# A change to a kernel

A Trainium2 kernel in Tile. Each change is traced through the code before it is run; then its result is given, and at the end why.

## The inputs

From the reference program:

~~~python
D_MODEL = 1024
BATCH = 1
SEQ = 512
DEPTH = 1
DEC_BATCH = 1
DEC_SEQ = 32
PAST_LEN = 1024
CHUNK = 64
D_HEAD = 64
H_A = 6
H_B = 6
H_M = 4
D_A = H_A * D_HEAD
D_B = H_B * D_HEAD
D_M = H_M * D_HEAD
D_MIX = D_A + D_B + D_M
A_LEFT_CHUNKS = 8
A_WINDOW = A_LEFT_CHUNKS * CHUNK
REL_CLIP = 256
H_IDX = 8
D_IDX = 32
TOPK_MAX = 256
N_MEM = 256
Q_BLOCK = 128
ROPE_THETA = 10000.0
EPS = 1e-6
ATTN_SCALE = D_HEAD ** -0.5
COL_SIZES = (D_A, D_A, D_A, D_A, D_B, D_B, D_B, D_B, D_M, D_M, H_IDX * D_IDX, D_IDX, H_IDX)
IN_COLS = sum(COL_SIZES)
kernel_name = 'hymba_chunk_band_dsa_memory_step'
_drawn_inputs = setup_inputs
def setup_inputs(seed: int = 0) -> dict:
    key = jax.random.key(seed)
    ks = jax.random.split(key, 18)
    nrm = lambda k, shape, scale=1.0: jax.random.normal(k, shape, jnp.float32) * scale
    a_rows = min(A_WINDOW, PAST_LEN)
    return {
        'x_prompt': nrm(ks[0], (BATCH, SEQ, D_MODEL)),
        'x_sample': nrm(ks[1], (DEC_BATCH, DEC_SEQ, D_MODEL)),
        'mem_prompt': nrm(ks[2], (BATCH, N_MEM, D_MODEL)),
        'cache_a_k': nrm(ks[3], (DEPTH, DEC_BATCH, a_rows, H_A, D_HEAD)),
        'cache_a_v': nrm(ks[4], (DEPTH, DEC_BATCH, a_rows, H_A, D_HEAD)),
        'cache_b_k': nrm(ks[5], (DEPTH, DEC_BATCH, PAST_LEN, H_B, D_HEAD)),
        'cache_b_v': nrm(ks[6], (DEPTH, DEC_BATCH, PAST_LEN, H_B, D_HEAD)),
        'cache_b_kidx': nrm(ks[7], (DEPTH, DEC_BATCH, PAST_LEN, D_IDX)),
        'cache_mem_k': nrm(ks[8], (DEPTH, DEC_BATCH, N_MEM, H_M, D_HEAD)),
        'cache_mem_v': nrm(ks[9], (DEPTH, DEC_BATCH, N_MEM, H_M, D_HEAD)),
        'norm_mix_g': 1.0 + nrm(ks[10], (DEPTH, D_MODEL), 0.02),
        'w_in': nrm(ks[11], (DEPTH, D_MODEL, IN_COLS), D_MODEL ** -0.5),
        'rel_bias_a': nrm(ks[12], (DEPTH, H_A, 2 * REL_CLIP + 1), 0.1),
        'norm_mem_g': 1.0 + nrm(ks[13], (DEPTH, D_MODEL), 0.02),
        'w_mem_kv': nrm(ks[14], (DEPTH, D_MODEL, 2 * D_M), D_MODEL ** -0.5),
        'w_out': nrm(ks[15], (DEPTH, D_MIX, D_MODEL), D_MIX ** -0.5),
        'norm_final_g': 1.0 + nrm(ks[16], (D_MODEL,), 0.02),
    }
def setup_inputs(seed=0):
    import zlib
    import numpy as np
    out = dict(_drawn_inputs(seed))
    spreads = {}
    factors = {'cache_a_k': 2.917,
     'norm_mix_g': 2.881,
     'rel_bias_a': 8.0,
     'norm_mem_g': 2.729,
     'norm_final_g': 2.857}
    for name, (base, spread) in spreads.items():
        noise = np.random.default_rng([zlib.crc32(name.encode()), seed]).standard_normal(out[name].shape)
        drawn = base * np.exp(spread * noise) if base else spread * noise
        out[name] = __import__('jax').numpy.asarray(drawn.astype(out[name].dtype))
    for name, factor in factors.items():
        out[name] = (out[name] * factor).astype(out[name].dtype)
    return out
~~~

## The kernel

This version passes the check below. Parts that the changes do not touch are left out, as marked.

~~~python
import heapq
from collections import deque
from contextlib import ExitStack
import concourse.bass as bass
import concourse.tile as tile
from concourse import mybir
from concourse.masks import make_identity
from concourse._compat import with_exitstack
F32 = mybir.dt.float32
F32R = mybir.dt.float32r
BF16 = mybir.dt.bfloat16
AF = mybir.ActivationFunctionType
# ... lines 13 to 15 left out
P = 128
# ... lines 17 to 19 left out
D = 1024
# ... lines 21 to 23 left out
NT = S // P
# ... lines 25 to 40 left out
class Op:
# ... lines 42 to 44 left out
        self.after = {}
    def enter(self, last):
        last.update(self.after)
# ... lines 48 to 65 left out
class Line:
    def __init__(self):
# ... lines 68 to 71 left out
        self.last = self.base.copy()
# ... lines 73 to 82 left out
    def cost(self, eng, op, outs, ins, kw):
# ... lines 84 to 104 left out
        if eng == "DVE":
            if op == "tensor_scalar" and chip and outs[0].dtype == F32 and "accum_out" not in kw:
                return 0.13 + n / 1920.0
            return (0.13 if op == "scalar_tensor_tensor" and chip else 0.07) + n / 960.0
        if eng == "ACT":
            t = 0.05 + 0.045 * bool(chip) + n / 1200.0 + (0.19 if "accum_out" in kw else 0)
# ... lines 111 to 117 left out
        if n == 1:
            return 0.57 if kw.get("op") == ALU.pow else 0.22
# ... lines 120 to 183 left out
    def op(self, eng, op, outs, ins, kw):
# ... lines 185 to 203 left out
        new = Op(eng, d, share, [(o, w) for o, w in deps.items()])
        for x in outs_:
            n, b = x.tensor.name, self.box(x)
            self.writes[n] = [e for e in self.writes[n]
                              if not all(q[0] <= p[0] and p[1] <= q[1] for p, q in zip(e[0], b))] + [(b, new)]
            self.reads[n] = {k: o for k, o in self.reads[n].items()
                             if not all(q[0] <= p[0] and p[1] <= q[1] for p, q in zip(k[0], b))}
        for x in ins_:
            self.reads[x.tensor.name][self.box(x), eng] = new
        for x in outs_ + ins_:
            self.users[x.tensor.name][eng] = new
# ... lines 215 to 218 left out
        self.queue[eng].append(new)
        if share and self.queue["POOL" if eng == "DVE" else "DVE"]:
            self.last = self.base.copy()
            self.events()
        else:
            self.begin(new, self.start(new))
    def start(self, o):
        t = self.last[o.eng]
        for j, written in o.deps:
            t = max(t, j.end + (self.lag(j.eng, o.eng) if written else 0.0 if j.eng == o.eng else self.lag(None, o.eng)))
        if o.share:
            t = max(t, self.last["DVE port" if o.eng == "POOL" else "POOL port"])
        return t
    def begin(self, o, t):
        last = self.last
        o.start = t
        if o.eng == "SP":
            o.end = max(t + 1.3, last["DMA"]) + o.d
            o.after = {"SP": t + 0.45, "DMA": o.end}
        else:
            d = o.d
            if o.eng == "PE":
                (self.window, self.busy, self.over, self.slow) = last["array"]
# ... lines 242 to 248 left out
        o.enter(last)
# ... lines 250 to 252 left out
        at = dict.fromkeys(self.queue, 0)
# ... lines 254 to 272 left out
    def at(self, *tiles):
        return When(lambda: max(self.had(x) for x in tiles), self.margin)
# ... lines 275 to 305 left out
    def run(self, quanta):
        for need in quanta:
            self.beside(lambda: max(self.had(x, "PE") for x in need))
    def wait(self, cond):
        while not cond():
            yield self.soon()
class Timed:
    def __init__(self, line, name, engine):
        self.line, self.name, self.engine = line, name, engine
    def __getattr__(self, op):
        fn = getattr(self.engine, op)
        def call(*args, **kw):
            out = kw["out"] if "out" in kw else args[0]
            outs = [out] + ([kw["accum_out"]] if "accum_out" in kw else [])
            if op == "activation":
                kw = dict(kw, func=args[2])
            ins = list(args if "out" in kw else args[1:]) + [x for n, x in kw.items() if n not in ("out", "accum_out")]
# ... lines 323 to 331 left out
        self.line, self.pool = line, pool
# ... lines 333 to 346 left out
def hybrid_step(ctx: ExitStack, tc: tile.TileContext, a: dict):
    ctx.enter_context(tc.manual_schedule())
    nc = tc.nc
    line = Line()
    V, G, A, PE, DMA = (Timed(line, n, e) for n, e in (("DVE", nc.vector), ("POOL", nc.gpsimd), ("ACT", nc.scalar),
                                                       ("PE", nc.tensor), ("SP", nc.sync)))
    def pool(stack, name, side):
        return Slots(line, stack.enter_context(tc.tile_pool(name=name, bufs=1, side=side, reuse_waits="tile")))
# ... lines 355 to 400 left out
    nhalf = cp.tile([P, 1], F32, name="nhalf")
# ... lines 402 to 422 left out
    def rounded(out, in_, scale=1.0):
        A.activation(out, in_, AF.Copy, scale=scale)
# ... lines 425 to 428 left out
    def scaled(out, in_, r):
        n = out.free_size()
        if line.clk["DVE"] + n / 960.0 <= line.clk["ACT"] + n / 1200.0:
            V.tensor_scalar(out, in_, r, None, op0=ALU.mult)
        else:
            A.activation(out, in_, AF.Copy, scale=r)
# ... lines 435 to 453 left out
    NATURAL = {"i": (QI, 296), "ka": (KA, 384), "va": (VA, 384), "kb": (KB, 384), "qb": (QB, 384), "vb": (VB, 384)}
    TURNED = {"qa": QA, "ga": GA, "qm": QM, "gm": GM, "gb": GB}
    for nm in ("i",) + EARLY + LATE:
        if nm in NATURAL:
            c0, n = NATURAL[nm]
            parties.append((nm, len(w_list), n))
            w_cols(w_in, c0, c0 + n)
        elif nm in ("mk", "mv"):
            c0 = 256 * (nm == "mv")
            w_cols(w_mem, c0, c0 + 256)
        else:
            c0 = TURNED[nm[:2]] + int(nm[2]) * P
            w_cols(w_in, c0, c0 + P, 4)
    n_in = len(w_list)
    for ks in (AM, B):
        for c0 in range(0, D, 512):
            for k in ks:
                w_cols(w_out, c0, c0 + 512, 1, k, k + 1)
# ... lines 472 to 500 left out
    def w_split():
        at = {}
        for i in range(len(w_list)):
# ... lines 504 to 539 left out
            tsub(V if i in WV else G, wl, raw, f(wh))
# ... lines 541 to 560 left out
    def sample_rows(nm, n, p):
# ... lines 562 to 567 left out
        if nm[0] == "v":
            G.memset(full[T:2 * T], 0.0)
            G.memset(full[2 * T:P], 0.0)
        A.copy(out, p[0:T, 0:n])
        for q in range(1, 4):
            yield max(line.at(out) - 0.2, line.idle(V) if nm[1:] == "b" else 0)
            V.tensor_tensor(out, p[q * T:(q + 1) * T, 0:n], out, op=ALU.add)
# ... lines 575 to 579 left out
        V.tensor_scalar(out, out, rs[0:T, NT:NT + 1], None, op0=ALU.mult)
# ... lines 581 to 585 left out
    def tokens(acc, xh, xl, w, c, t, c0, c1, first, last):
        wh, wl = w
        o = acc[:, c0:c1]
        for kk in range(2):
# ... lines 590 to 592 left out
            PE.matmul(o, h, wh[:, kk, c0:c1], start=first and kk == 0, stop=False)
            PE.matmul(o, l, wh[:, kk, c0:c1], start=False, stop=False)
            PE.matmul(o, h, wl[:, kk, c0:c1], start=False, stop=last and kk == 1)
# ... lines 596 to 617 left out
    def group_t(done, then=None):
# ... lines 619 to 622 left out
        for c in range(2):
            wh, wl = w_next()
            for kk in range(4):
                k = 4 * c + kk
                yield (wh, wl, xTh[c][:, kk, :], xTl[c][:, kk, :]) + (tuple(acc) if k == 0 else ())
                for w, x, first, last in ((wh, xTh, k == 0, False), (wh, xTl, False, False), (wl, xTh, False, k == NK - 1)):
                    for j in range(2):
                        PE.matmul(acc[j][:, 0:H], w[:, kk, :], x[c][:, kk, j * H:(j + 1) * H], start=first, stop=last)
# ... lines 631 to 670 left out
    def part(h, l, raw, g):
        A.activation(h, raw, AF.Copy, scale=g)
        yield line.at(h) - 0.2
        V.scalar_tensor_tensor(l, raw, g, f(h), op0=ALU.mult, op1=ALU.subtract)
    def x_split():
        for c in range(NK // 2):
# ... lines 677 to 684 left out
            G.tensor_tensor(xF[:, k, :], t[:, :, S:N], gT[0][:, k].unsqueeze(2).broadcast_to([P, 2, T]), op=ALU.mult)
# ... lines 686 to 693 left out
    def rows_load():
# ... lines 695 to 698 left out
        if i < 2:
            t = rp.tile([P, D], F32, tag="nat", name="nat", bufs=2)
        else:
            if i > NT + 1:
                yield from line.wait(lambda: all(i in met for i in range(4)))
            t = cp.tile([P, D], F32, tag=("ka", "va", "ysS", "rank", "gate0")[i - 2], name="nat")
        DMA.dma_start(t[:n], src[r0:r0 + n, :])
        rows_in.append(t)
    def norms():
        for i in range(NT + 1 + NM // P):
# ... lines 709 to 712 left out
            junk = (rp if i <= NT else cp).tile([P, D], BF16, tag="junk" if i <= NT else "q0", name="junk")
            A.activation(junk[:n], t[:n], AF.Square, scale=D ** -0.5, accum_out=ss[:n, i:i + 1])
            yield line.at(ss[:n, i:i + 1]) - 0.2
            V.tensor_scalar(ss[:n, i:i + 1], ss[:n, i:i + 1], EPS, None, op0=ALU.add)
            G.tensor_tensor(rs[:n, i:i + 1], ss[:n, i:i + 1], nhalf[:n], op=ALU.pow)
            normed.add(i)
# ... lines 719 to 734 left out
    line.until(lambda g=x_load(): next(g, 1) == 1)
    make_identity(nc, ident)
    G.memset(nhalf, -0.5)
    A.activation(m8[:, 0:1], nhalf, AF.Copy)
# ... lines 739 to 742 left out
        fill, line.warm = line.warm, None
# ... lines 744 to 746 left out
        line.warm = fill
    line.warm = warm
# ... lines 749 to 766 left out
    G.memset(mb0, 0.0)
    G.memset(mb0[0:64, 64:128], BIG)
# ... lines 769 to 774 left out
    def load_tables(d):
# ... lines 776 to 778 left out
        def scale():
            yield from line.wait(lambda: count["scored"] > 1)
            for t in range(NT):
                yield from line.wait(lambda: t in normed)
                for nm in (f"cos{d}", f"sin{d}"):
                    x = ctab[nm][:, t, :]
                    yield line.at(x, rs[:, t:t + 1])
                    G.tensor_scalar(x, x, rs[:, t:t + 1], None, op0=ALU.mult)
                over[d, t] = True
        if d == 64:
            line.spawn(scale())
    def rope(out, src, rows, nh, d, cos, sin, eng=None):
# ... lines 791 to 796 left out
        V.tensor_tensor(o2, v2, sv, op=ALU.mult)
        V.tensor_tensor(out, src.rearrange("p (h d) -> p h d", d=d), cos.unsqueeze(1).broadcast_to([rows, nh, d]),
                        op=ALU.mult)
        (eng or least(out, V, G)).tensor_tensor(out, t1[:rows, 0:n].rearrange("p (h d) -> p h d", d=d), out, op=ALU.add)
    def rope_s(x, rows, nh, d, cos, sin):
# ... lines 802 to 808 left out
        V.tensor_tensor(t1.rearrange("p (h s d) -> p h s d", s=2, d=h2), v2, sv, op=ALU.mult)
        yield line.idle(V)
        xv = x.rearrange("p (h d) -> p h d", d=d)
        V.tensor_tensor(xv, xv, cos.unsqueeze(1).broadcast_to([rows, nh, d]), op=ALU.mult)
        yield line.idle(V)
        V.tensor_tensor(x, t1, x, op=ALU.add)
        give(p)
    ident4 = rp.tile([P, T], F32, name="ident4")
    for r in range(0, P, T):
        G.tensor_copy(ident4[r:r + T], ident[r:r + T, r:r + T])
# ... lines 819 to 821 left out
    def i_done(t, acc):
# ... lines 823 to 825 left out
        if t > 0:
            A.activation(wI[:, t, :], acc[:, 288:296], AF.Copy, scale=1.0 / 16)
# ... lines 828 to 831 left out
        G.tensor_scalar(key, key, rs[:, t:t + 1], None, op0=ALU.mult)
        if t > 0:
            r = rs[:, t:t + 1]
            G.tensor_scalar(wI[:, t, :], wI[:, t, :], r, r, op0=ALU.mult, op1=ALU.mult)
        indexed.append(t)
    gw = rp.tile([P, NK, 32], F32, name="gw")
    def key_weights():
        for c in range(NK // 2):
# ... lines 840 to 842 left out
            G.tensor_tensor(gw[:, k, :], raws[c][:, :, 256:288], gT[0][:, k].unsqueeze(2).broadcast_to([P, 2, 32]),
                            op=ALU.mult)
# ... lines 845 to 885 left out
    line.run(index_group())
    line.warm = None
# ... lines 888 to 903 left out
        rows = dst.shape[0]
# ... lines 905 to 918 left out
    def picks():
        for t in range(1, NT):
# ... lines 921 to 926 left out
            V.tensor_scalar(y, y, 0.9 * TAKEN, BIG, op0=ALU.is_gt, op1=ALU.mult)
        over["picks"] = True
    def index_prompt():
# ... lines 930 to 942 left out
        for t in range(1, NT):
# ... lines 944 to 958 left out
            for h in range(8):
# ... lines 960 to 965 left out
                if h == 0:
                    V.tensor_scalar(y, r[:, 0:n], wI[:, t, 0:1], None, op0=ALU.mult)
                else:
                    V.scalar_tensor_tensor(y, r[:, 0:n], wI[:, t, h:h + 1], y, op0=ALU.mult, op1=ALU.add)
# ... lines 970 to 972 left out
    def index_sample():
# ... lines 974 to 984 left out
        for h in range(8):
            V.tensor_scalar(wsel[T * (h % 4):T * (h % 4 + 1), h // 4, :, :],
                            ident[0:T, 0:T].unsqueeze(1).broadcast_to([T, 4, T]), wS[:, h:h + 1], None, op0=ALU.mult)
# ... lines 988 to 1046 left out
    def sample_choice():
# ... lines 1048 to 1050 left out
        G.iota(dig, pattern=[[0, 1]], base=0, channel_multiplier=1)
        V.tensor_scalar(dig, dig, 5, None, op0=ALU.logical_shift_right)
        V.memset(dig[0:T], 1)
        G.memset(over4, 0.0)
        for r in range(T, P, T):
            G.tensor_copy(over4[r:r + T], ident[r:r + T, r:r + T].unsqueeze(1).broadcast_to([T, 4, T]))
        V.memset(bf["min"], float(NKS - 2 * TOPK_S) + 0.5)
        def passed(of, bias, least_):
            yield line.at(bias)
            A.activation(junkS, of, AF.Sign, bias=bias, accum_out=s_)
# ... lines 1061 to 1070 left out
        V.tensor_scalar(neg, dig, 30, None, op0=ALU.logical_shift_left)
        flips(neg)
        V.tensor_scalar(neg, neg, flp, None, op0=ALU.bitwise_xor)
        for b in range(30, -1, -2):
            p = yield from passed(ysS, f(neg), bf["min"])
            V.tensor_scalar(ok, p[:, 0:1], 0.5, 1.5, op0=ALU.mult, op1=ALU.add)
            give(p)
            new = thr[b // 2 % 2]
            if b == 30:
                V.tensor_scalar(nxt, ok, 30, None, op0=ALU.logical_shift_left)
                flips(nxt)
                V.tensor_scalar(new, nxt, flp, None, op0=ALU.bitwise_xor)
            else:
                V.tensor_scalar(new, ok, b, old, op0=ALU.logical_shift_left, op1=ALU.bitwise_xor)
            old = new
            if b:
                V.tensor_scalar(neg, dig, b - 2, old, op0=ALU.logical_shift_left, op1=ALU.bitwise_xor)
# ... lines 1088 to 1091 left out
        V.tensor_scalar(t, f(old), -1.0, None, op0=ALU.mult)
        V.scalar_tensor_tensor(m, t, -1.0, t, op0=ALU.mult, op1=ALU.max)
        V.scalar_tensor_tensor(t, m, 1.1754944e-38, t, op0=ALU.is_ge, op1=ALU.mult)
        yield line.idle(V)
        V.tensor_scalar(junkS, ysS, t, None, op0=ALU.is_gt, op1=ALU.add, accum_out=c)
        for i in range(2):
            yield line.idle(V)
            ys = ysS[:, i * HS:(i + 1) * HS]
            V.tensor_scalar(work, ys, t, 3e38, op0=ALU.is_le, op1=ALU.mult)
            yield line.idle(V)
            V.tensor_tensor_reduce(work, in0=work, in1=ys, scale=1.0, scalar=3e38, op0=ALU.add, op1=ALU.min,
                                   accum_out=(m, tr_)[i])
        V.tensor_tensor(m, m, tr_, op=ALU.min)
        V.tensor_scalar(c, c, float(TOPK_S), 1.0, op0=ALU.is_ge, op1=ALU.subtract)
        V.scalar_tensor_tensor(m, c, 3.4e38, m, op0=ALU.mult, op1=ALU.add)
        V.tensor_tensor(t, t, m, op=ALU.max)
        yield line.idle(V)
        V.tensor_scalar(junkS, ysS, t, None, op0=ALU.is_gt, op1=ALU.add, accum_out=c)
        V.tensor_scalar(need, c, -1.0, TOPK_S + 0.5, op0=ALU.mult, op1=ALU.add)
        V.tensor_scalar(junkS, ysS, t, None, op0=ALU.is_equal)
        yield line.idle(V)
        V.tensor_tensor_scan(rank, junkS, junkS, 0.0, op0=ALU.add, op1=ALU.max)
        yield line.idle(V)
        V.scalar_tensor_tensor(rank, rank, need, junkS, op0=ALU.is_lt, op1=ALU.mult)
        yield line.idle(V)
        V.tensor_scalar(ysS, ysS, t, BIG, op0=ALU.is_le, op1=ALU.mult)
        yield line.idle(V)
        V.scalar_tensor_tensor(ysS, rank, 0.5, ysS, op0=ALU.is_lt, op1=ALU.mult)
# ... lines 1120 to 1135 left out
    def gate(nm):
        m, i = "abm".index(nm[1]), int(nm[2])
        def rest(g):
# ... lines 1139 to 1142 left out
            A.activation(t, g, AF.Tanh, scale=0.5)
            yield line.at(t) - 0.2
            if least(g, V, G) is V:
                V.scalar_tensor_tensor(g, t, 1.0, g, op0=ALU.add, op1=ALU.mult)
            else:
                G.tensor_tensor(t, t, g, op=ALU.mult)
                G.tensor_tensor(g, t, g, op=ALU.add)
# ... lines 1150 to 1152 left out
            if left[m, i] == 0:
                gated.add((m, i))
            if left[m] == 0:
                gated.add(m)
        def done(sl, p):
            g = gates[m][:, i, sl]
            V.tensor_tensor(g, p, rb[:, sl], op=ALU.mult)
# ... lines 1160 to 1162 left out
    def queries(nm):
        qT, i = queried["abm".index(nm[1])], int(nm[2])
        def done(sl, p):
            V.scalar_tensor_tensor(qT[:, i, sl], p, -0.125, rb[:, sl], op0=ALU.mult, op1=ALU.mult)
# ... lines 1167 to 1175 left out
    def projections(order):
        nonlocal ka, va
        for nm in order:
# ... lines 1179 to 1187 left out
            if nm[0] == "g":
                line.run(gate(nm))
            elif nm[0] == "q" and nm != "qb":
                line.until(lambda: "rb" in over)
                line.run(queries(nm))
            elif nm[0] == "m":
                line.run(memory(nm, mk if nm == "mk" else mv, f"new_mem_{nm[1]}_p"))
            else:
# ... lines 1196 to 1200 left out
                line.run(project(nm, natural[nm], None if nm == "qb" else of + "_p", of + "_s"))
    def sample(mix, nh, nb, kt, cv, qT, kn, vn, pts, zin):
# ... lines 1203 to 1219 left out
        for g0 in range(0, nh, 4):
# ... lines 1221 to 1226 left out
            if mix == 0:
                V.tensor_scalar(z[0:rows], z[0:rows], -1.0, None, op0=ALU.mult)
# ... lines 1229 to 1240 left out
            for sc, (k0, n) in zip(scs, cuts):
                if mix != 2:
                    V.tensor_tensor_reduce(z[0:rows, k0:k0 + n], in0=sc[0:rows, 0:n], in1=z[0:rows, k0:k0 + n],
                                           scale=1.0, scalar=3e38, op0=ALU.add,
                                           op1=ALU.min, accum_out=st[0:rows, np_:np_ + 1])
# ... lines 1246 to 1253 left out
            A.activation(z[0:rows, 0:nk], src[0:rows, 0:nk], AF.Exp, scale=-1.0, bias=st[0:rows, 4:5],
                         accum_out=st[0:rows, 5:6])
# ... lines 1256 to 1259 left out
            V.tensor_scalar(z[0:rows, 0:nk], z[0:rows, 0:nk], st[0:rows, 6:7], None, op0=ALU.mult)
            yield line.sure(z)
            blocks = []
            for k0 in range(0, nk, 512):
# ... lines 1264 to 1274 left out
                else:
                    G.memset(pt[T:2 * T, 0:rows], 0.0)
                    G.memset(pt[2 * T:P, 0:rows], 0.0)
# ... lines 1278 to 1306 left out
            for e, r in enumerate(HEADS):
                V.scalar_tensor_tensor(ov[r, m0:m1, :], p[r, n * e:n * (e + 1)].rearrange("p (m c) -> p m c", c=T), 0.5,
                                       gates[mix][r, m0:m1, S:N], op0=ALU.mult, op1=ALU.mult)
# ... lines 1310 to 1321 left out
    def out_sample():
        yield from line.wait(lambda: count["done"] >= n_am and 2 in over)
        yield cp.free("q2")
        x = cp.tile([T, D], F32, tag="q2", name="xrS")
        xrS.append(x)
        DMA.dma_start(x, a["x_sample"])
        for need, at_, rows in (((0, 2), 0, (0,)), ((0, 2), 4, (512,)), ((1, 2), 8, (0, 512))):
# ... lines 1329 to 1342 left out
    def out_rows(xrS, ps, rows):
        for p, c0 in zip(ps, rows):
            x = xrS[:, c0:c0 + 512]
            for q in range(4):
                yield max(line.at(p, x) - 0.2, line.idle(V))
                V.tensor_tensor(x, p[q * T:(q + 1) * T, :], x, op=ALU.add)
            give(p)
        if len(rows) > 1:
            yield from line.wait(lambda: ready)
            for c0 in rows:
                yield from settle(NT, c0, 512)
# ... lines 1354 to 1389 left out
    def parts(name, src, w, scale, sub):
        h = ap.tile([P, S], F32R, tag=name, name=name)
        l = ap.tile([P, S], F32R, tag=name + "l", name=name + "l")
        rounded(h[:, 0:w], src, scale)
        yield line.at(h) - 0.3
        if scale == 1.0:
            tsub(sub, l[:, 0:w], src, f(h)[:, 0:w])
        else:
            sub.scalar_tensor_tensor(l[:, 0:w], src, scale, f(h)[:, 0:w], op0=ALU.mult, op1=ALU.subtract)
# ... lines 1399 to 1401 left out
    def split_q(src, scale, sub):
        return parts("q", src, S, scale, sub)
# ... lines 1404 to 1432 left out
    class Pair:
# ... lines 1434 to 1436 left out
        def finish(self, o_ps, sl):
# ... lines 1438 to 1441 left out
            V.scalar_tensor_tensor(o[:, 0:n], o_ps[:, 0:n], 0.5, gates[self.m][:, self.hp, sl], op0=ALU.mult,
                                   op1=ALU.mult)
# ... lines 1444 to 1447 left out
            tsub(G, l[:, self.hp, sl], o[:, 0:n], f(h)[:, self.hp, sl])
    class Masked:
# ... lines 1450 to 1474 left out
        def exp(self, src, i):
            t, r, c, n = self.parts[i]
            for e in range(2):
                x = src[r][e][:, c:c + n]
                yield line.at(x, self.of(0, i, e)) - LAG
                A.activation(self.z[r][e][:, c:c + n], x, AF.Exp, scale=-1.0, bias=self.of(0, i, e),
                             accum_out=self.of(1, i, e))
        def score(self, sc):
            for i, (t, r, c, n) in enumerate(self.parts):
                for e in range(2):
                    x = sc[r][e][:, c:c + n]
                    yield line.at(x) - LAG
                    V.tensor_tensor_reduce(self.z[r][e][:, c:c + n], in0=x, in1=self.sub(e, t, n), scale=1.0, scalar=3e38,
                                           op0=ALU.add, op1=ALU.min, accum_out=self.of(0, i, e))
# ... lines 1489 to 1568 left out
    def biases():
        for h in range(6):
# ... lines 1571 to 1575 left out
            if h % 2:
                yield line.at(t)
                V.tensor_scalar(t, t, -1.0, None, op0=ALU.mult)
                yield line.at(t) - 0.2
                G.memset(t[0:64, :, S - 64:S], BIG)
# ... lines 1581 to 1585 left out
    for hp in range(3):
        pair = Pair(0, hp, lambda hp=hp: both(split_q(queried[0][:, hp, 0:S], 1.0, G), keys_of(ka, hp)), lambda: va)
        pair.needs = lambda hp=hp: 2 * hp + 1 in nbs and f"qa{hp}" in over
        units += [Masked(pair, ts, lambda e, t, n, hp=hp: nbs[2 * hp + e][:, S - n:S]) for ts in TILES]
    for hp in range(2):
        pair = Pair(2, hp, lambda hp=hp: both(split_q(queried[2][:, hp, 0:S], 1.0, G), keys_of(mk, hp)), lambda: mv)
# ... lines 1592 to 1601 left out
    projections(EARLY)
    projections(LATE)
    line.until(lambda: 1 in gated and all(n in over and n in news for n in ("kb", "qb", "vb")))
    rox.close()
    xpx.close()
    ob = pool(ctx, "ob", "left")
    wq.append(pool(ctx, "wq", "left"))
    xr = [ob.tile([P, D], F32, name=f"xr{t}") for t in range(NT - 1)]
    for t in range(NT - 1):
        DMA.dma_start(xr[t], a["x_prompt"][t * P:(t + 1) * P, :])
    def last_rows():
        yield from line.wait(lambda: xrS)
        xr.extend([cp.tile([P, D], F32, tag="gate2", name="xr3"), xrS[0]])
        DMA.dma_start(xr[NT - 1], a["x_prompt"][(NT - 1) * P:S, :])
    line.spawn(last_rows())
    def sample_b():
        sp = pool(p2, "sp", "right")
        kt = [sp.tile([P, NKS], F32, name="keysB")]
        pts = [cp.tile([P, S], F32, tag=tag, name="ptS") for tag in ("mk", "mv")]
        kt += [ob.tile([P, NKS + (i - 1) * P], F32, name=f"keysB{i}") for i in range(1, 3)]
        for m, t in enumerate(kt):
            DMA.dma_start(t[:, 0:PAST], a["cache_b_k"][m * P:(m + 1) * P, :])
        cbv = []
        def values():
            yield from line.wait(lambda: used["done"] >= n_in + 4)
            cbv.extend((yield from load_cache(("gate0", "q0"), 4, a["cache_b_v"])))
        line.spawn(values())
        yield from line.wait(lambda: "choice" in over and all(n in news for n in ("kb", "qb", "vb")))
        z2 = cp.tile([P, NKS], F32, tag="rank", name="z2")
        V.tensor_copy(z2[0:2 * T], ysS[0:2 * T])
        yield from room()
        qbS = sp.tile([P, 3, T], F32, name="qbS")
        p = bank()
        for hp in range(3):
            PE.transpose(p[:, hp * T:(hp + 1) * T], news["qb"][:, hp * P:(hp + 1) * P], ident[:T, :T])
        rounded(qbS, p[:, 0:3 * T].rearrange("p (m c) -> p m c", m=3), -0.125)
        give(p)
        yield from sample(1, 6, 8, [t[:, 0:NKS] for t in kt], cbv, qbS, news["kb"], news["vb"],
                          pts + [kt[2][:, NKS:]],
                          lambda g0, rows: z2 if g0 else ysS)
    line.spawn(sample_b())
    def out_part(ks, c0, done, order, apart=()):
        ws = []
        for t in order:
            halves = 2 if t in apart else 1
            n = 512 // halves
            for f0 in range(0, 512, n):
                line.until(lambda: len(xr) > t)
                acc, = take(1)
                o = acc[:, 0:n]
                for i, k in enumerate(ks):
                    if i == len(ws):
                        ws.append(w_next(1 + i))
                    wh, wl = (w[:, 0, f0:f0 + n] for w in ws[i])
                    st, en = i == 0, i == len(ks) - 1
                    m, kk = (0, k) if k < 3 else (1, k - 3) if k < 6 else (2, k - 6)
                    unit = next(u for u in units if (u.pair.m, u.pair.hp) == (m, kk) and u.sl.start <= t * P < u.sl.stop)
                    line.until(lambda: unit.done)
                    h, l = (x[:, kk, t * P:(t + 1) * P] for x in oT[m])
                    yield (wh, wl, h, l) + ((acc,) if st else ())
                    PE.matmul(o, h, wh, start=st, stop=False)
                    PE.matmul(o, l, wh, start=False, stop=False)
                    PE.matmul(o, h, wl, start=False, stop=en)
                line.spawn(evict([acc], [1], lambda _, p, t=t, f0=f0, n=n: residual(t, p[:, 0:n], c0 + f0, n),
                                 lambda t=t, f0=f0, n=n: done(t, c0 + f0, n)))
    def residual(t, acc, c0, n):
        x = xr[t][:, c0:c0 + n]
        V.tensor_tensor(x, acc[:, 0:n], x, op=ALU.add)
    for c0 in range(0, D, 512):
        line.run(out_part(AM, c0, lambda *_: None, range(NT)))
    gf = sq = ss = None
    def final():
        nonlocal gf, sq, ss
        yield from line.wait(lambda: 1 in over and count["done"] == len(units))
        p2.close()
        fp = pool(ctx, "fp", "left")
        gf = fp.tile([P, D], F32, name="gf")
        DMA.dma_start(gf, a["norm_final_g"].unsqueeze(0).broadcast_to([P, D]))
        sq = fp.tile([P, 512], F32, name="sq")
        ss = fp.tile([P, NT + 1, 8], F32, name="ss")
# ... lines 1682 to 1687 stand in the diff
        j = pieces[t]
        pieces[t] += 1
# ... lines 1690 to 1719 stand in the diff
                          range(NT), (NT - 1,) if c0 else ()))
    while line.tasks:
        line.task()
_OUTS = [
    ("y_prompt", (S, D), (1, S, D)), ("y_sample", (T, D), (1, T, D)),
    ("new_a_k_p", (S, 384), (1, 1, S, 6, 64)), ("new_a_v_p", (S, 384), (1, 1, S, 6, 64)),
    ("new_b_k_p", (S, 384), (1, 1, S, 6, 64)), ("new_b_v_p", (S, 384), (1, 1, S, 6, 64)),
    ("new_b_kidx_p", (S, 32), (1, 1, S, 32)),
    ("new_mem_k_p", (NM, 256), (1, 1, NM, 4, 64)), ("new_mem_v_p", (NM, 256), (1, 1, NM, 4, 64)),
    ("new_a_k_s", (T, 384), (1, 1, T, 6, 64)), ("new_a_v_s", (T, 384), (1, 1, T, 6, 64)),
    ("new_b_k_s", (T, 384), (1, 1, T, 6, 64)), ("new_b_v_s", (T, 384), (1, 1, T, 6, 64)),
    ("new_b_kidx_s", (T, 32), (1, 1, T, 32)),
]
def _layout(inputs):
    import numpy as np
    two_d = {
        "x_prompt": (S, D), "x_sample": (T, D), "mem_prompt": (NM, D), "cache_a_v": (S, 384), "cache_b_v": (PAST, 384),
        "cache_mem_v": (NM, 256), "w_in": (D, 3880), "w_mem_kv": (D, 512), "w_out": (D, D), "norm_final_g": (D,),
    }
    turned = {
        "cache_a_k": (S, 384), "cache_b_k": (PAST, 384), "cache_b_kidx": (PAST, 32), "cache_mem_k": (NM, 256),
        "norm_mix_g": (NK, P), "norm_mem_g": (NK, P),
    }
    arrays = {n: np.ascontiguousarray(np.asarray(inputs[n]).reshape(s)) for n, s in two_d.items()}
    arrays.update((n, np.ascontiguousarray(np.asarray(inputs[n]).reshape(s).T)) for n, s in turned.items())
    arrays["x_t"] = np.ascontiguousarray(np.concatenate([arrays["x_prompt"], arrays["x_sample"]]).T)
    arrays["mem_t"] = np.ascontiguousarray(arrays["mem_prompt"].T)
    table = np.asarray(inputs["rel_bias_a"])[0]
    d = np.clip((S - P) + np.arange(P)[:, None] - np.arange(S)[None, :], -256, 256) + 256
    arrays["bias_p"] = np.ascontiguousarray(table[:, d].transpose(1, 0, 2))
    d = np.clip(S + np.arange(T)[:, None] - np.arange(N)[None, :], -256, 256) + 256
    arrays["bias_s"] = np.ascontiguousarray(table[:, d].reshape(6 * T, N))
    pos = np.concatenate([np.arange(S), PAST + np.arange(T)]).astype(np.float32)
    for w in (64, 32):
        inv = (10000.0 ** (-np.arange(w // 2) * 2.0 / w)).astype(np.float32)
        ang = pos[:, None] * inv[None, :]
        c, s = np.cos(ang), np.sin(ang)
        arrays[f"cos{w}"] = np.concatenate([c, c], axis=1)
        arrays[f"sin{w}"] = np.concatenate([-s, s], axis=1)
    return arrays
def _build(arrays):
    import concourse.bacc as _bacc
    nc = _bacc.Bacc("TRN2", target_bir_lowering=False, num_devices=1)
    args = {}
    for name, v in arrays.items():
        args[name] = nc.dram_tensor(f"in_{name}_dram", v.shape, mybir.dt.from_np(v.dtype), kind="ExternalInput").ap()
    for i, (name, shape, _) in enumerate(_OUTS):
        args[name] = nc.dram_tensor(f"out_{i}_dram", shape, F32, kind="ExternalOutput").ap()
    with tile.TileContext(nc) as tc:
        hybrid_step(tc, args)
    return nc
def kernel(**inputs):
    from concourse.bass_utils import run_bass_kernel_spmd as _run
    arrays = _layout(inputs)
    nc = _build(arrays)
    r = _run(nc, [{f"in_{k}_dram": v for k, v in arrays.items()}], core_ids=[0])
    return tuple(r.results[0][f"out_{i}_dram"].reshape(full) for i, (_, _, full) in enumerate(_OUTS))
~~~

## The check

Each version is built for the chip and then run in the instruction-level simulator with its race detector on. The run must end, and the outputs must be finite and agree with the reference within bounds. A version can fail by a data race, a semaphore race, a deadlock, NaN or inf, wrong values, a read of memory that it has not written, or a refusal by the build. The simulator fills memory that was never written with NaN and refuses most reads of bytes that still belong to an earlier tile. Tile gives a tile its slot at its first write; tiles of one tag take their slots in the order in which the code first writes them, while other ready work may be reordered; a deadlock over slots is found when the kernel is built.

## Change 1, to the kernel above

~~~diff
--- before.py
+++ after.py
@@ -1682,6 +1682,7 @@
         ready.append(True)
     line.spawn(final())
     pieces = [0] * (NT + 1)
+    GAINED = 768
     def settle(t, c0, n):
         rows = P if t < NT else T
         x = xr[t][:, c0:c0 + n]
@@ -1690,30 +1691,33 @@
         yield from line.wait(lambda: ready)
         s_ = ss[:rows, t, :]
         new, run, old = s_[:, 2 * j:2 * j + 1], s_[:, 2 * j + 1:2 * j + 2], s_[:, 2 * j - 1:2 * j]
-        last = t == NT - 1 and c0 + n == D
+        last = c0 + n == D
         yield line.at(x) - 0.2
-        if last:
-            V.tensor_tensor_reduce(sq[:rows, 0:n], in0=x, in1=x, scale=1.0 / D, scalar=0.0, op0=ALU.mult, op1=ALU.add,
-                                   accum_out=new)
+        if last and NT - 2 <= t < NT:
+            V.tensor_tensor_reduce(sq[:rows, 0:n], in0=x, in1=x, scale=1.0 / D, scalar=old, op0=ALU.mult, op1=ALU.add,
+                                   accum_out=run)
         else:
             A.activation(sq[:rows, 0:n], x, AF.Square, scale=D ** -0.5, accum_out=new)
-        if j == 0 or t == NT - 2:
-            G.tensor_tensor(x, x, gf[:rows, c0:c0 + n], op=ALU.mult)
-        yield line.at(new) - 0.2
-        if c0 + n < D:
+            yield line.at(new) - 0.2
             if j == 0:
                 V.tensor_scalar(run, new, EPS, None, op0=ALU.add)
             else:
                 G.tensor_tensor(run, new, old, op=ALU.add)
+        if last:
+            yield line.at(run) - 0.2
+            G.tensor_tensor(run, run, nhalf[:rows], op=ALU.pow)
+        m = min(n, GAINED - c0)
+        if m > 0:
+            G.tensor_tensor(x[:, 0:m], x[:, 0:m], gf[:rows, c0:c0 + m], op=ALU.mult)
+        if not last:
             return
-        G.tensor_tensor(run, new, old, op=ALU.add)
-        G.tensor_tensor(run, run, nhalf[:rows], op=ALU.pow)
         yield line.at(run) - 0.2
         y = xr[t]
-        m = D if t == NT - 2 else 512
+        m = GAINED - P if t == NT - 1 else GAINED
         A.activation(y[:rows, 0:m], y[:rows, 0:m], AF.Copy, scale=run)
-        if m < D:
-            V.scalar_tensor_tensor(y[:rows, m:D], y[:rows, m:D], run, gf[:rows, m:D], op0=ALU.mult, op1=ALU.mult)
+        if m < GAINED:
+            V.tensor_scalar(y[:rows, m:GAINED], y[:rows, m:GAINED], run, None, op0=ALU.mult)
+        V.scalar_tensor_tensor(y[:rows, GAINED:D], y[:rows, GAINED:D], run, gf[:rows, GAINED:D], op0=ALU.mult, op1=ALU.mult)
         DMA.dma_start(a["y_prompt"][t * P:(t + 1) * P, :] if t < NT else a["y_sample"], y)
     for c0 in range(0, D, 512):
         line.run(out_part(B, c0, lambda t, c, n: line.spawn(settle(t, c, n)),
~~~

### Trace

1. The diff, hunk by hunk.
- Hunk 1: adds `GAINED = 768`, a column split of D = 1024.
- Hunk 2a: `last` becomes `c0 + n == D` for every tile.
- Hunk 2b: for t = 2 and 3 (NT = 4) the last piece uses `V.tensor_tensor_reduce` with `scalar=old`, `accum_out=run`. It touches `sq`, `ss`, `xr[t]`.
- Hunk 2c: the running-sum update moves into the `else` branch, and the `pow` moves ahead of the gain multiply.
- Hunk 2d: the gain multiply covers `x[:, 0:m]` with `m = min(n, GAINED - c0)`.
- Hunk 2e: the final scaling of `y` is split at m, 768 and 1024 between ScalarE and VectorE.
No pool, tag, PSUM bank or semaphore is added.

2. Pieces that reach `settle`. The B pass runs c0 = 0, 512 with `apart = (NT - 1,) if c0 else ()`.
- t = 0, 1, 2: (0, 512) with j = 0, (512, 512) with j = 1.
- t = 3: (0, 512) j = 0, (512, 256) j = 1, (768, 256) j = 2.
- t = 4, the sample: `out_rows` calls `settle(NT, c0, 512)` for rows (0, 512), so j = 0, 1, with 32 rows.
`last` holds at (512, 512) for t = 0, 1, 2, 4 and at (768, 256) for t = 3. These are the pieces where the old `if c0 + n < D: ... return` did not return. Never is j = 0 last, so the empty-looking slice `old` at j = 0 stays unused.

3. Slots in `ss` ([128, 5, 8] fp32). `new`, `run`, `old` are columns 2j, 2j+1, 2j-1. The largest is j = 2: 4, 5, 3, inside 8. Is `old` written before the new read?
- t = 2, j = 1: `old` is column 1, written at j = 0 by `V.tensor_scalar(run, new, EPS, None, op0=ALU.add)`.
- t = 3, j = 1: not last, so ScalarE writes column 2 and `G.tensor_tensor(run, new, old, op=ALU.add)` writes column 3 from columns 2 and 1. At j = 2 `old` is column 3.
Column 2 for t = 2 and column 4 for t = 3 are no longer written. In that branch no line reads `new`, and `yield line.at(new)` now sits in the `else`.

4. Issue order of writer and reader of `old`. Tile tracks dependencies through the order the code traces, so the writer must be traced first. The pieces of t = 0 to 3 are separate tasks from `line.spawn(settle(t, c, n))`. The tight pair is t = 3, j = 1 against j = 2. The j = 1 task traces its write of column 3 after two yields: `line.at(x) - 0.2`, then `line.at(new) - 0.2`. Before the change j = 2 read column 3 after its own two yields. Now it reads after one, `line.at(x) - 0.2`. Can j = 2 resume first?
- j = 1 writes at about the end of residual 1, plus a ScalarE Square over 256 columns. The cost line gives 0.05 + 0.045 + 256/1200 + 0.19, about 0.50.
- j = 2 resumes at about the end of residual 2. Between the two residuals lie the matmuls of the second half: three per k, with B holding the three k of mix 1 (`(1, k - 3) if k < 6`) among others, so at least nine matmuls of 256 columns, about 1 µs or more at 256/2.4 GHz each.
By these figures j = 1 leads by roughly half a microsecond. The margin shrinks if ScalarE is backed up, for example by the 768-column Copy of t = 2 (about 0.74) traced ahead of the Square. It also shrinks if both residuals queue on a busy VectorE. The task scheduler, `evict` and `had` are in lines left out, so this order is likely and not proved. For t = 2 the j = 0 piece belongs to the earlier c0 pass, a whole pass ahead.

5. Value of the seeded reduce. Does `scalar=old` act as the start value, and is it scaled? The printed uses give `scalar=3e38` with `op1=ALU.min` and `scalar=0.0` with `op1=ALU.add`: each is the identity of op1, which marks `scalar` as the seed. With `scale` applied to the x·x elements, `run` = old + Σx²/1024, the earlier `new + old`. The Trainium skill, page "DVE: scalar operands, raw-bit mode, write accounting and state across instructions", states that a [P, 1] pointer scalar gives one value per partition. `old` is fp32, in SBUF, on partitions 0 to 127 like `x`, so all inputs start in quadrant 0. Whether this builder accepts an access pattern for `scalar`, and whether it leaves the seed unscaled, the Trainium skill does not say; every printed use passes an immediate.

6. The `else` branch on a last piece: t = 0, 1, 4, j = 1. ScalarE writes column 2, GpSimd writes column 3 = column 2 + column 1, then `pow` with `nhalf` = -0.5 in place. The sum includes EPS once, from j = 0. Each Q7 core keeps its own 16 partitions here, and Tile places the read-after-write waits on `run`.

7. Gain coverage, `m = min(n, 768 - c0)`.
- (0, 512): m = 512, columns 0:512.
- (512, 512): m = 256, columns 512:768.
- (512, 256): m = 256, columns 512:768.
- (768, 256): m = 0, skipped by `if m > 0`.
Every tile has 0:768 gained once. The multiply is traced after the Square or reduce of the same piece, so squares come from ungained x through the write-after-read edge. It now comes one yield later for non-last pieces, and in the same resumption as the `run` update, so step 4's order covers it. `gf` is loaded before `ready.append(True)`, which `settle` awaits.

8. Final scaling.
- t ≠ 3: m = 768; ScalarE scales 0:768 by `run`; the `tensor_scalar` is skipped; `scalar_tensor_tensor` applies `run` and `gf` to 768:1024.
- t = 3: m = 640; ScalarE 0:640, VectorE 640:768 by `run`, then 768:1024 by `run` and `gf`.
Ranges are disjoint and total 1024; each column gets `run` once and `gf` once. The operands are SBUF fp32 from partition 0. `xr[4]` is [32, 1024], so `y[:rows]` and the `y_sample` DMA match.

9. Shared scratch `sq` [128, 512]: n ≤ 512. It now has VectorE writers for t = 2 as well. It is never read, and successive writes are ordered by Tile's write-after-write tracking. No block with waits of its own was removed except the yield in step 4.

10. Weighing. The arithmetic of steps 6 to 8 matches the old result, and no fault is certain. The riskiest new access is the read of column 3 as `scalar=old` at t = 3, j = 2. It is closed by `G.tensor_tensor(run, new, old, op=ALU.add)` at j = 1, provided the nine matmuls keep that line traced first; otherwise unwritten memory would be read. Second comes a refusal of the pointer seed at build. The forecast is a pass.

Verdict before the run: it passes the check (chance of passing: 80 in 100).

### Result

The version read memory that it had not written, or went out of bounds.

~~~text
RuntimeError: Attempt to read data for sbuf tensor ss_4509 (id: 522) accessed memory that's potentially conflicting with
  - q_4104 (line 336, id: 489)
~~~

## Trying a fix

Step 4 named the fault: the seeded reduce can be traced before the column `old` is written. `ss_4509` (id 522) is then read where bytes still belong to `q_4104` (line 336, id 489). The message gives no column, so tiles 2 and 3 both need the order enforced.

~~~diff
--- before.py
+++ after.py
@@ -1683,4 +1683,5 @@
     line.spawn(final())
     pieces = [0] * (NT + 1)
+    summed = [0] * (NT + 1)
     GAINED = 768
     def settle(t, c0, n):
@@ -1693,4 +1694,5 @@
         new, run, old = s_[:, 2 * j:2 * j + 1], s_[:, 2 * j + 1:2 * j + 2], s_[:, 2 * j - 1:2 * j]
         last = c0 + n == D
+        yield from line.wait(lambda: summed[t] >= j)
         yield line.at(x) - 0.2
         if last and NT - 2 <= t < NT:
@@ -1704,4 +1706,5 @@
             else:
                 G.tensor_tensor(run, new, old, op=ALU.add)
+            summed[t] += 1
         if last:
             yield line.at(run) - 0.2
~~~

Each piece now starts only after its predecessor has traced the write of `run`, so Tile sees writer before reader for `old` in both branches. Piece 0 passes at once, and no predecessor waits for a successor, so no cycle arises. No memory is added. What remains is a missed dependency on the pointer seed, an unwanted scaling of it, or a shifted task order exposing another fault; these look less likely than a pass. Chance of passing: 82 in 100.

The patched version passed the check.

The pass confirms that tracing the writer of `old` first cures this read; the patched version was not run on a chip. It does not show which tile failed. The wait stands before the branch, so it also guards the `else` read, and it holds back Squares that never read `old`: more order than the seeded read needs. The try tested its three edits together only.

## Why change 1 failed

The rule: Tile takes dependencies from the order in which instructions are traced, so a read traced before its writer gets no wait on it.

In the passing kernel `old` was read after the reader's own `line.at(new)` yield. For t = 2 both Squares also queued on ScalarE. That was a timing margin, not a guard.

A chip would be harmed (not run): stale bytes would seed the sum of squares and mis-scale those rows.

The trace in hindsight. Step 4 asked the right question, "Can j = 2 resume first?", and answered from a cost estimate: "j = 1 leads by roughly half a microsecond". It still conceded "likely and not proved", and step 10 counted the access as closed "provided the nine matmuls keep that line traced first". No printed line enforces that order.

Step 4 also dismissed t = 2 as "a whole pass ahead". That assumed pieces start as their matmuls finish. The printed `yield from line.wait(lambda: ready)` holds every piece until `final` has passed `1 in over and count["done"] == len(units)`. Pieces that gather there can resume close together, and the reader then needs one yield where the writer needs two. Whether they gathered in this build is not shown, and the lines that choose which task resumes next are left out.

Step 3's "written at j = 0" named the writer of `old` but not its place in trace order. The patched version fixes that place with `summed`.

To carry over. Where spawned generator tasks trace a Tile kernel and one task reads what another writes, look for a condition that makes the writer trace first, above all when a change moves the read ahead of a yield. Count the yields on both sides from the last gate they share, because a cost-model margin does not order them.
